# A change to a kernel

A Trainium2 kernel in raw Bass. Each change is traced through the code before it is run; then its result is given, and at the end why.

## The inputs

From the reference program:

~~~python
D_MODEL = 1024
BATCH = 1
SEQ = 1024
DEPTH = 1
N_MIXERS = 2
N_ATTN_LAYERS = (DEPTH + N_MIXERS - 1) // N_MIXERS
N_CONV_LAYERS = DEPTH // N_MIXERS
HEAD_DIM = 64
N_Q_HEADS = D_MODEL // HEAD_DIM
N_KV_HEADS = 4
GQA_GROUP = N_Q_HEADS // N_KV_HEADS
WINDOW = 128
Q_DIM = N_Q_HEADS * HEAD_DIM
KV_DIM = N_KV_HEADS * HEAD_DIM
QKV_DIM = Q_DIM + 2 * KV_DIM
NUM_BUCKETS = 32
MAX_EXACT = NUM_BUCKETS // 2
MAX_DISTANCE = 128
CONV_CHANNELS = D_MODEL
CONV_WIDTH = 31
N_EXPERTS = 32
TOP_K = 4
D_EXPERT = D_MODEL
SWIGLU_LIMIT = 7.0
SWIGLU_ALPHA = 1.702
EXPERT_BLOCK = 128
NORM_EPS = 1e-5
NEG_INF = -1e30
kernel_name = "hybrid_swa_conformer_moe_adaln"
_drawn_inputs = setup_inputs
def setup_inputs(seed: int = 0) -> dict:
    key = jax.random.key(seed)
    ks = jax.random.split(key, 32)
    D, E, F = D_MODEL, N_EXPERTS, D_EXPERT
    nrm = lambda k, shape, s: jax.random.normal(k, shape, jnp.float32) * s
    return {
        "x": nrm(ks[0], (BATCH, SEQ, D), 1.0),
        "c": nrm(ks[1], (BATCH, D), 1.0),
        "w_mod": nrm(ks[2], (DEPTH, D, 6 * D), 0.5 * D ** -0.5),
        "b_mod": nrm(ks[3], (DEPTH, 6 * D), 0.02),
        "norm_mix_g": 1.0 + nrm(ks[4], (DEPTH, D), 0.02),
        "norm_ffn_g": 1.0 + nrm(ks[5], (DEPTH, D), 0.02),
        "attn_w_qkv": nrm(ks[6], (N_ATTN_LAYERS, D, QKV_DIM), D ** -0.5),
        "attn_b_qkv": nrm(ks[7], (N_ATTN_LAYERS, QKV_DIM), 0.02),
        "attn_w_o": nrm(ks[8], (N_ATTN_LAYERS, Q_DIM, D), Q_DIM ** -0.5),
        "attn_b_o": nrm(ks[9], (N_ATTN_LAYERS, D), 0.02),
        "attn_sinks": nrm(ks[10], (N_ATTN_LAYERS, N_Q_HEADS), 0.5),
        "rel_bias_table": nrm(ks[11], (NUM_BUCKETS, N_Q_HEADS), 0.5),
        "conv_w_in": nrm(ks[12], (N_CONV_LAYERS, D, 2 * CONV_CHANNELS), D ** -0.5),
        "conv_b_in": nrm(ks[13], (N_CONV_LAYERS, 2 * CONV_CHANNELS), 0.02),
        "conv_w_dw": nrm(ks[14], (N_CONV_LAYERS, CONV_WIDTH, CONV_CHANNELS), CONV_WIDTH ** -0.5),
        "conv_b_dw": nrm(ks[15], (N_CONV_LAYERS, CONV_CHANNELS), 0.02),
        "conv_ln_g": 1.0 + nrm(ks[16], (N_CONV_LAYERS, CONV_CHANNELS), 0.02),
        "conv_ln_b": nrm(ks[17], (N_CONV_LAYERS, CONV_CHANNELS), 0.02),
        "conv_w_out": nrm(ks[18], (N_CONV_LAYERS, CONV_CHANNELS, D), CONV_CHANNELS ** -0.5),
        "conv_b_out": nrm(ks[19], (N_CONV_LAYERS, D), 0.02),
        "router_w": nrm(ks[20], (DEPTH, D, E), D ** -0.5),
        "router_b": nrm(ks[21], (DEPTH, E), 0.01),
        "moe_w_in": nrm(ks[22], (DEPTH, E, D, 2 * F), D ** -0.5),
        "moe_b_in": nrm(ks[23], (DEPTH, E, 2 * F), 0.02),
        "moe_w_out": nrm(ks[24], (DEPTH, E, F, D), F ** -0.5),
        "moe_b_out": nrm(ks[25], (DEPTH, E, D), 0.02),
        "final_norm_g": 1.0 + nrm(ks[26], (D,), 0.02),
    }
def setup_inputs(seed=0):
    import zlib
    import numpy as np
    out = dict(_drawn_inputs(seed))
    spreads = {}
    factors = {'norm_mix_g': 8.0,
     'norm_ffn_g': 3.404,
     'attn_b_qkv': 6.055,
     'attn_b_o': 5.728,
     'attn_sinks': 59.876,
     'router_b': 21.902,
     'moe_b_in': 8.0,
     'moe_b_out': 41.676,
     'final_norm_g': 7.717}
    for name, (base, spread) in spreads.items():
        noise = np.random.default_rng([zlib.crc32(name.encode()), seed]).standard_normal(out[name].shape)
        drawn = base * np.exp(spread * noise) if base else spread * noise
        out[name] = __import__('jax').numpy.asarray(drawn.astype(out[name].dtype))
    for name, factor in factors.items():
        out[name] = (out[name] * factor).astype(out[name].dtype)
    return out
~~~

## The kernel

This version passes the check below. Parts that the changes do not touch are left out, as marked.

~~~python
import numpy as np
import concourse.bass as bass
from concourse import mybir
from contextlib import ExitStack
P = 128
D = 1024
SEQ = 1024
KT = D // P
TT = SEQ // P
HD = 64
NQ, NKV, GRP = 16, 4, 4
QKV = 1536
NBUCKET = 32
E = 32
# ... lines 15 to 18 left out
UNITS = TT * NKV
# ... lines 20 to 27 left out
PIECE = 4096
NPIECE = 6
NRUN = 4
# ... lines 31 to 34 left out
V_BMOD, V_GMIX, V_GFFN, V_BQKV, V_BO, V_N = 0, 48, 56, 64, 76, 84
# ... lines 36 to 41 left out
    return sum(wide_count if wide(q) else narrow_count for q in range(r))
def turns(r):
    return [(a, 2 if P + 32 * a < WIDTHS[r] else 1, q) for a in range(P // 32) if 32 * a < WIDTHS[r] for q in range(P // 32)]
def program(nc, x, c, w_mod, vecs, w_qkv, w_o, sinks, rel_table, router_w, router_b,
# ... lines 46 to 51 left out
    AX = mybir.AxisListType
    ctx = ExitStack()
    with ctx:
        def sb(name, shape, dt=f32):
            return ctx.enter_context(nc.sbuf_tensor(name, shape, dt))
        def sem(name):
            return ctx.enter_context(nc.semaphore(name))
# ... lines 59 to 64 left out
        ring = sb("ring", [P, NPIECE * PIECE])
        xr = sb("xr", [P, TT, D])
# ... lines 67 to 74 left out
        late = 2 * PIECE
# ... lines 76 to 102 left out
        xn2 = U[:, 0:2048].rearrange("p (b n) -> p b n", b=2)
        h2T = U[:, 2048:4096].rearrange("p (b k n) -> p b k n", b=2, k=KT)
# ... lines 105 to 154 left out
        yg = ring[:, 0:NYG * TOPK * D].rearrange("p (b j n) -> p b j n", b=NYG, j=TOPK)
        outb = ring[:, 16384:18432].rearrange("p (b n) -> p b n", b=2)
        junk3 = ring[:, 18432:19456]
        ident = sb("ident", [P, P])
        ones = sb("ones", [P, P])
# ... lines 160 to 164 left out
        modT = sb("modT", [P, 48])
# ... lines 166 to 169 left out
        Af = sb("Af", [P, KT])
# ... lines 171 to 179 left out
        rstd = sb("rstd", [P, 3 * TT + 2])
# ... lines 181 to 183 left out
        row_w, row_base, row_iota, row_rank = slots[:, 0:E], slots[:, E:2 * E], slots[:, 2 * E:4 * E], slots[:, 4 * E:5 * E]
        experts = vecr[0:1, 0:E].bitcast(i32)
# ... lines 186 to 191 stand in the diff
        e_i = U[:, 15744:15744 + E].bitcast(i32)
        e_f = sb("e_f", [P, E])
# ... lines 194 to 200 left out
        lg = sb("lg", [P, E])
# ... lines 202 to 210 left out
        ps = ctx.enter_context(nc.psum_tensor("ps", [P, 8 * 512], f32))
        def bank(b, n=1):
# ... lines 213 to 219 stand in the diff
        s_v = sem("dve_chain"); s_a = sem("act_chain")
        s_pl = sem("place_row_ready"); s_cs = sem("sigmoid_c"); s_ca = sem("silu_c")
# ... lines 222 to 233 left out
        s_rec = sem("denominators_ready"); s_gt = sem("gated_ready"); s_dg = sem("diag_ready"); s_bc = sem("broadcast_product"); s_gB = sem("gates_broadcast"); s_xb = sem("x_plus_bias")
        s_op = sem("o_product"); s_x1 = sem("x1_ready"); s_sq2 = sem("squares2_done"); s_rstd2 = sem("rstd2_ready"); s_xn2 = sem("xn2_ready")
        s_xnd = [sem(f"xn_stored{b}") for b in range(2)]; s_x2 = sem("xn2_transposed"); s_h2a = sem("h2T_ready")
# ... lines 237 to 245 left out
        s_wl = [sem(f"piece_loaded{p}") for p in range(NPIECE)]
# ... lines 247 to 277 left out
            else:
                eng.wait_ge(s_qa, by_act.index(n) + 1)
# ... lines 280 to 307 stand in the diff
            return bank(1) if n == len(o_parts) - 1 else bank(7 - 2 * (n % 2))
        def q_bank(n):
# ... lines 310 to 312 left out
        def load_piece(eng, e, p, done):
            eng.dma_start(piece(p).rearrange("p (q n) -> p q n", q=NRUN),
                          moe_w[bass.ds(e, 1), p].rearrange("o q p n -> (o p) q n")).then_inc(done, 16)
        def load_runs(eng, e, p, first, end, done):
            eng.dma_start(piece(p).rearrange("p (q n) -> p q n", q=NRUN)[:, first:end, :],
                          moe_w[bass.ds(e, 1), p, first:end].rearrange("o q p n -> (o p) q n")).then_inc(done, 16)
# ... lines 319 to 331 left out
        def _(sp):
# ... lines 333 to 341 left out
            def load_x(t):
                sp.dma_start(xr[:, t, :], x[t * P:(t + 1) * P, :]).then_inc(s_x[t], 16)
# ... lines 344 to 365 left out
            sp.dma_start(bias_rows_d, rowsR.rearrange("h (o n) -> h o n", o=1).to_broadcast([NQ, P, RROW])).then_inc(s_Rd, 16)
# ... lines 367 to 378 left out
            def store_normed(t):
                sp.wait_ge(s_xn2, t + 1)
                sp.dma_start(xn_d[t * P:(t + 1) * P, :], xn2[:, t % 2, :]).then_inc(s_xnd[t % 2], 16)
            def store_x1(t):
                sp.wait_ge(s_x1, parts_to[t])
                sp.dma_start(acc_d[t * P:(t + 1) * P, :], xr[:, t, :]).then_inc(s_x1d, 16)
            sp.wait_ge(s_x1, parts_to[0])
            for b in range(2):
                sp.dma_start(acc_d[SEQ + b * P:SEQ + (b + 1) * P, :], xr[:, 0, :]).then_inc(s_x1d, 16)
            for t in range(TT - 2):
                store_x1(t)
                store_normed(t)
            sp.wait_ge(s_pv, UNITS)
            sp.wait_ge(s_sadd, UNITS)
            mb_v = moe_b.rearrange("(e i v) p -> v e i p", e=E, v=4)
            for v in range(4):
                sp.dma_start(mb4[v * E:(v + 1) * E, :].rearrange("e (i p) -> e i p", p=P), mb_v[v]).then_inc(s_mb, 16)
# ... lines 396 to 403 stand in the diff
                e = sp.value_load(experts[:, r:r + 1], min_val=0, max_val=E - 1)
                for p in range(NPIECE):
                    if r:
# ... lines 407 to 417 stand in the diff
            for t in range(TT):
                sp.dma_start(xr[:, t, :], acc_d[t * P:(t + 1) * P, :]).then_inc(s_x[t], 16)
            for t in range(TT):
                sp.wait_ge(s_ob, t + 1)
                sp.dma_start(out[t * P:(t + 1) * P, :], xr[:, t, :]).then_inc(s_st[t % 2], 16)
# ... lines 423 to 427 left out
            with sp.If(n_more >= 1):
# ... lines 429 to 436 left out
                for t in range(TT):
                    sp.dma_start(xr[:, t, :], acc_d[t * P:(t + 1) * P, :]).then_inc(s_x[t], 16)
# ... lines 439 to 444 left out
        def _(pool):
            pc = [0]
            def link(ins):
                pc[0] += 1
                ins.then_inc(s_p, 1)
                pool.wait_ge(s_p, pc[0])
            pool.memset(mhalf[:, :], -0.5)
            pool.memset(ones[:, :], 1.0)
            pool.memset(cpad, 0.0)
            link(pool.memset(ident[:, :], 0.0))
            pool.iota(places_i, pattern=[[1, IDS]], base=0, channel_multiplier=0)
            pool.affine_select(out=ident[:, :], in_=ident[:, :], compare_op=ALU.not_equal, fill=1.0,
                               base=0, pattern=[[-1, P]], channel_multiplier=1)
            pool.affine_select(out=tri[:, :], in_=ones[:, :], compare_op=ALU.is_gt, fill=0.0,
# ... lines 459 to 462 left out
            def rstd_of(first, n):
                link(pool.tensor_scalar(var[:, first:first + n], ss[:, first:first + n], 1.0 / D, EPS, ALU.mult, ALU.add))
                return pool.tensor_tensor(out=rstd[:, first:first + n], in0=var[:, first:first + n],
                                          in1=mhalf[:, 0:n], op=ALU.pow)
            for t in range(TT):
# ... lines 468 to 470 left out
                pool.tensor_scalar(scale_x[:, t, :], ident[:, :], rstd[:, t:t + 1], None, ALU.mult).then_inc(s_xn, 1)
            pool.wait_ge(s_gB, 1)
            for t in range(TT):
                pool.tensor_tensor(out=xr[:, t, :], in0=xr[:, t, :], in1=gboB, op=ALU.add).then_inc(s_xb, 1)
            for n in range(TT):
                pool.wait_ge(s_sq2, n + 1)
                rstd_of(TT + n, 1).then_inc(s_rstd2, 1)
            for b in range(2):
                pool.wait_ge(s_xnd[b], TT // 2 * 16)
# ... lines 480 to 551 left out
            with pool.If(n_more >= 1):
# ... lines 553 to 566 left out
                with pool.Fori(0, NOVER) as i:
                    with pool.If(i < n_more):
# ... lines 569 to 575 left out
                        pool.indirect_dma_start(out=xg[:, 0, :], out_offset=None, in_=xn_d,
                                                in_offset=bass.IndirectOffsetOnAxis(ap=idx_o, axis=0)).then_inc(s_og, 16)
# ... lines 578 to 590 left out
        def _(act):
            ac = [0]
            def link(ins):
                ac[0] += 1
                ins.then_inc(s_a, 1)
                act.wait_ge(s_a, ac[0])
            act.dma_start(table[:, :], rel_table).then_inc(s_small, 16)
            act.dma_start(bucketR, bucket_rows).then_inc(s_small, 16)
            act.dma_start(fillR, window_fill).then_inc(s_small, 16)
# ... lines 600 to 602 left out
            act.activation(vecT[:, :], bank(6)[:, 0:V_N], ACT.Copy).then_inc(s_vecT, 1)
            def squares(t):
# ... lines 605 to 607 left out
                act.activation(junk1, xr[:, t, :], ACT.Square, accum_out=ss[:, t:t + 1]).then_inc(s_sq, 1)
# ... lines 609 to 622 left out
            act.dma_start(bvB[:, :], vecs.rearrange("r n -> (r n)")[(V_BQKV + 10) * P:(V_BQKV + 12) * P]
                           .partition_broadcast(P)).then_inc(s_bv, 16)
            act.dma_start(sinkB[:, :], sinks.partition_broadcast(P)).then_inc(s_bv, 16)
# ... lines 626 to 628 left out
            def exps(u):
                act.wait_ge(s_nm, u + 1)
                for r in range(GRP):
                    act.activation(scores[:, u % 2, r, P:], scores[:, u % 2, r, P:], ACT.Exp,
                                   bias=negm[:, u % 2, r:r + 1], accum_out=rs[:, u % 2, r:r + 1])
                act.activation(es[:, u % 2, :], dsk[:, u % 2, :], ACT.Exp).then_inc(s_exp, 1)
            def normalise(u):
                act.wait_ge(s_rec, u + 1)
                for r in range(GRP):
                    last = act.activation(scores[:, u % 2, r, P:], scores[:, u % 2, r, P:], ACT.Copy,
                                          scale=rec[:, u % 2, r:r + 1])
                last.then_inc(s_nrm, 1)
            for n in by_act:
                kind, m, h = groups[n]
                act.wait_ge(s_qkv, n + 1)
                if kind == "k":
                    for z in range(2):
                        part = slice(64 * z, 64 * z + 64)
                        last = act.activation(kT[part, 2 * m + z, h * 512:h * 512 + 512], group_bank(n)[part, :], ACT.Identity,
                                              bias=vecT[part, V_BQKV + 8 + m:V_BQKV + 9 + m])
                else:
                    if m == 0:
                        act.wait_ge(s_msum, NMOD)
                    last = act.activation(qT[:, 0, m, :], group_bank(n), ACT.Identity, scale=0.125, bias=bq8[:, m:m + 1])
# ... lines 653 to 659 left out
                elif n == 1:
                    for t in range(5, TT):
                        tile_evacuate(t)
            def attn_evacuate(u):
                b, g = u // NKV, u % NKV
                act.wait_ge(s_pv, u + 1)
                act.activation(attnT[:, 2 * g:2 * g + 2, b * P:(b + 1) * P],
                               bank(6)[:, 0:256].rearrange("p (m n) -> p m n", m=2), ACT.Copy).then_inc(s_at, 1)
            def squares2(t):
                act.wait_ge(s_x1, parts_to[t])
                if t:
                    act.wait_ge(s_sq2, t)
                act.activation(junk2, xr[:, t, :], ACT.Square, accum_out=ss[:, TT + t:TT + t + 1]).then_inc(s_sq2, 1)
            def h2_evacuate(t, h):
# ... lines 674 to 683 stand in the diff
                    act.dma_start(wr[:, :, :], router_w.rearrange("(k p) n -> p k n", p=P)).then_inc(s_router, 16)
                if 1 <= u < UNITS:
# ... lines 686 to 692 stand in the diff
                if u - 1 in q_late:
                    m, z = q_late[u - 1]
                    act.wait_ge(s_qkv, len(groups) + u)
                    act.activation(qT[:, 1, m, z * 256:z * 256 + 256], q_bank(u - 1)[:, 0:256], ACT.Identity, scale=0.125,
                                   bias=bq8[:, m:m + 1])\
# ... lines 698 to 703 stand in the diff
                act.wait_ge(s_xtp, q + 1)
                n = WIDTHS[0]
                for k in (2 * q, 2 * q + 1):
                    at = k % 2 * 256
                    last = act.activation(xT[:, k, 0:n], bank(first_bank[q])[:, at:at + n], ACT.Identity,
                                          scale=Af[:, k:k + 1], bias=modT[:, 24 + k:25 + k])
                last.then_inc(s_xT, 1)
            def rows_scale(r, first, end):
                act.wait_ge(s_xv, r)
                for k in range(first, end):
# ... lines 714 to 718 left out
                    last = act.activation(columns_of(r)[:, k, 0:WIDTHS[r]], rows, ACT.Identity, scale=Af[:, k:k + 1],
                                          bias=modT[:, 24 + k:25 + k])
                if end == KT:
                    last.then_inc(s_xT, 1)
            def final_squares(t):
                act.wait_ge(s_x[t], 32)
                if t:
                    act.wait_ge(s_sq3, t)
                act.activation(junk5, xr[:, t, :], ACT.Square, accum_out=ss[:, 16 + t:17 + t]).then_inc(s_sq3, 1)
            def slot(r):
                n = WIDTHS[r]
                for j in range(8):
                    act.wait_ge(s_gr, r * 8 + j + 1)
                    act.activation(sbuf_[:, j % 2, 0:n], gbuf[:, j % 2, 0:n], ACT.Sigmoid, scale=1.702)\
                        .then_inc(s_sg, 1)
                    if r == E - 1 and j >= 4:
                        final_squares(j - 4)
                    if r % 2 and r + 1 < E:
# ... lines 737 to 748 stand in the diff
            act.wait_ge(s_lg, TT)
            for q in range(0, FIRST_ROUNDS, 2):
# ... lines 751 to 756 left out
            for h in range(2):
                half = slice(h * 512, h * 512 + 512)
                act.wait_ge(s_ye, gathers[LAST_SLOT] + h + 1)
                act.activation(junk5[0:n, half], ysb[0:n, 0, half], ACT.Square, scale=D ** -0.5,
# ... lines 761 to 763 left out
            with act.If(n_more >= 1):
                with act.Fori(0, NOVER) as i:
                    with act.If(i < n_more):
                        act.wait_ge(s_ox, i * 1 + 1)
                        for k in range(KT):
                            last = act.activation(xT[:, k, 0:P], bank(4 + k // 4)[:, k % 4 * P:(k % 4 + 1) * P], ACT.Identity,
                                                  scale=Af[:, k:k + 1], bias=modT[:, 24 + k:25 + k])
                        last.then_inc(s_oxT, 1)
                        for j in range(8):
                            act.wait_ge(s_ogr, i * 8 + j + 1)
                            act.activation(sbuf_[:, j % 2, 0:P], gbuf[:, j % 2, 0:P], ACT.Sigmoid, scale=1.702).then_inc(s_osg, 1)
                        for m in range(8):
                            act.wait_ge(s_omm, i * 16 + 8 + m + 1)
                            act.activation(yT[:, m, 0:P], bank(m % 4)[:, 0:P], ACT.Identity, scale=modT[:, 40 + m:41 + m],
                                           bias=bias_now[:, 16 + m:17 + m]).then_inc(s_ome, 1)
                for t in range(TT):
# ... lines 780 to 782 left out
                    act.activation(junk3, xr[:, t, :], ACT.Square, accum_out=ss[:, 16 + t:17 + t]).then_inc(s_sq3, 1)
        @block.vector
        def _(dve):
            vc = [0]
            def link(ins):
                vc[0] += 1
                ins.then_inc(s_v, 1)
                dve.wait_ge(s_v, vc[0])
# ... lines 791 to 805 left out
            dve.wait_ge(s_small, 48)
# ... lines 807 to 851 left out
            dve.wait_ge(s_bv, 32)
# ... lines 853 to 870 left out
            link(dve.tensor_tensor(out=gbo[:, :], in0=modT[:, 16:24], in1=vecT[:, V_BO:V_BO + 8], op=ALU.mult))
            dve.wait_ge(s_qkv, by_dve[-1] + 1)
            for n in range(2 * KT):
                k = n % KT
                col = modT[:, 16 + k:17 + k] if n < KT else gbo[:, k:k + 1]
                dve.tensor_scalar(diag[:, n, :], ident[:, :], col, None, ALU.mult).then_inc(s_dg, 1)
            link(dve.tensor_tensor(out=key_mask[:, 0, :], in0=tri[:, :], in1=ident[:, :], op=ALU.add))
# ... lines 878 to 883 left out
            def scores_in(u):
# ... lines 885 to 896 left out
                link(dve.tensor_reduce(out=mx[:, u % 2, :], in_=wrapped, axis=AX.X, op=ALU.max))
# ... lines 898 to 901 left out
            def probs_out(u):
# ... lines 903 to 906 left out
                for v in range(2 if u // NKV else 1):
                    last = dve.tensor_tensor(out=probsT[:, u % 2, v, :].rearrange("p (h n) -> p h n", h=GRP), in0=src,
                                             in1=key_mask[:, v:v + 1, :].to_broadcast([P, GRP, P]), op=ALU.mult)
# ... lines 910 to 914 left out
            def o_gate(n):
                _, t, lo, hi = o_parts[n]
                dve.wait_ge(s_op, n + 1)
                if n:
                    dve.wait_ge(s_x1, n)
                dve.tensor_tensor(out=gated[:, 0:hi - lo], in0=o_bank(n)[:, 0:hi - lo], in1=gmB[:, lo:hi], op=ALU.mult).then_inc(s_gt, 1)
            def residual(n):
                _, t, lo, hi = o_parts[n]
                dve.wait_ge(s_gt, n + 1)
                dve.wait_ge(s_xb, t + 1)
                dve.tensor_tensor(out=xr[:, t, lo:hi], in0=xr[:, t, lo:hi], in1=gated[:, 0:hi - lo], op=ALU.add).then_inc(s_x1, 1)
# ... lines 926 to 940 stand in the diff
                link(dve.tensor_copy(here, idx8[:, 0:TOPK]))
                link(dve.tensor_tensor(out=onehot,
                                       in0=here.rearrange("p (j o) -> p j o", o=1).to_broadcast([P, TOPK, E]),
                                       in1=e_f[:, :].rearrange("p (o e) -> p o e", o=1).to_broadcast([P, TOPK, E]),
                                       op=ALU.is_equal))
                dve.tensor_reduce(out=mask[:, t % 2, :], in_=onehot.rearrange("p j e -> p e j"), axis=AX.X,
                                  op=ALU.add).then_inc(s_mask, 1)
            def count(t):
# ... lines 949 to 952 left out
                    dve.tensor_copy(macc[:, 0, :], mask[:, 0, :]).then_inc(s_macc, 1)
                dve.wait_ge(s_macc, t + 1)
# ... lines 955 to 967 stand in the diff
                link(dve.tensor_tensor(out=ohp[:, :, :], in0=onehot,
                                       in1=choice_bank(t)[:, 0:E].rearrange("p (o e) -> p o e", o=1).to_broadcast([P, TOPK, E]),
                                       op=ALU.mult))
                link(dve.tensor_reduce(out=here, in_=ohp[:, :, :], axis=AX.X, op=ALU.add))
# ... lines 972 to 974 left out
            def add_list(t):
                dve.wait_ge(s_list, t + 1)
                src = bank(3)[:, 288:288 + IDS]
                if t:
                    ins = dve.tensor_tensor(out=ids_f, in0=src, in1=ids_f, op=ALU.add)
                else:
                    ins = dve.tensor_copy(ids_f, src)
                ins.then_inc(s_idf, 1)
                dve.wait_ge(s_idf, t + 1)
            scores_in(0)
            for u in range(STEPS):
                if 1 <= u <= UNITS and u - 1 not in waits_late:
                    probs_out(u - 1)
                if u < UNITS and u - 1 not in waits_late:
                    denominators(u)
                if u + 1 < UNITS:
                    scores_in(u + 1)
                if u - 1 in o_at:
                    o_gate(o_at[u - 1])
                    residual(o_at[u - 1])
                if u in place_at:
                    places(place_at[u])
                if u in waits_late:
# ... lines 998 to 1019 stand in the diff
            link(dve.tensor_scalar(keycol4, bank(2)[:, 288:289], float(E), p_e[:, 0:1], ALU.mult, ALU.subtract))
            link(dve.scalar_tensor_tensor(out=junk4, in0=keyrow, scalar=keycol4, in1=ones[:, 0:E], op0=ALU.is_gt, op1=ALU.mult,
# ... lines 1022 to 1024 left out
            add_list(TT - 1)
# ... lines 1026 to 1031 left out
            dve.tensor_tensor(out=perm_diag, in0=perm4.rearrange("p (o e) -> p o e", o=1).to_broadcast([P, 4, E]),
                              in1=in_group.rearrange("p (v o) -> p v o", o=1).to_broadcast([P, 4, E]), op=ALU.mult).then_inc(s_perm, 1)
            link(dve.tensor_tensor(out=gates[:, :, :], in0=top8[:, :, 0:TOPK],
                                   in1=top8[:, :, 0:1].to_broadcast([P, TT, TOPK]), op=ALU.subtract))
# ... lines 1036 to 1059 left out
            link(dve.tensor_tensor(out=biasT[:, 16:24, :], in0=bsrc[:, 16:24, :],
                                   in1=modT[:, 40:48].rearrange("p (n o) -> p n o", o=1).to_broadcast([P, 8, E]), op=ALU.mult))
# ... lines 1062 to 1070 left out
            dve.tensor_scalar(dg[:, 1, :], ident[0:E, 0:E], thrcol, None, ALU.mult)
            dve.tensor_scalar(dg[:, 2, :], ident[0:E, 0:E], ovrcol, None, ALU.mult).then_inc(s_plt, 1)
# ... lines 1073 to 1258 left out
        def _(pe):
            pe.wait_ge(s_const, 1)
            pe.wait_ge(s_vec, 16)
            pe.transpose(bank(6)[:, 0:V_N], vecr[:, :], ident[0:V_N, 0:V_N]).then_inc(s_vT, 1)
# ... lines 1263 to 1302 left out
            pe.wait_ge(s_small, 48)
# ... lines 1304 to 1330 left out
            for n, (kind, m, h) in enumerate(groups):
# ... lines 1332 to 1352 left out
                for piece_n in mod_after.get(n, ()):
                    mod_products(piece_n)
                for b in gates_after.get(n, ()):
                    pe.wait_ge(s_modT, NMOD)
                    pe.wait_ge(s_dg, b + 1)
                    pe.matmul(bank(4, 4)[:, b * P:(b + 1) * P], ones[:, :], diag[:, b, :], start=True, stop=True)\
# ... lines 1359 to 1362 left out
            def probs_transpose(u):
# ... lines 1364 to 1366 left out
                for place in range(GRP):
                    last = pe.transpose(bank(4)[:, place * P:(place + 1) * P], scores[:, u % 2, place, P:], ident[:, :])
# ... lines 1369 to 1383 left out
            def o_product(n):
                _, t, lo, hi = o_parts[n]
                if t == 0:
                    pe.wait_ge(s_wo[lo // 512], 16)
                pe.wait_ge(s_at, 4 * t + 4)
# ... lines 1389 to 1395 stand in the diff
                    last = pe.matmul(o_bank(n)[:, 0:hi - lo], attnT[:, k, t * P:(t + 1) * P], wo[:, k, lo:hi],
                                     start=(k == 0), stop=(k == KT - 1))
                last.then_inc(s_op, 1)
            def q_product(m, z):
                if m or z:
                    pe.wait_ge(s_qa, len(by_act) + 2 * m + z - 1)
                for k in range(KT):
                    last = pe.matmul(q_bank(2 * m + z)[:, 0:256], wq[:, k, m * P:(m + 1) * P], hT[:, k, 512 + z * 256:768 + z * 256],
# ... lines 1404 to 1427 stand in the diff
                last.then_inc(s_lg, 1)
            def ranks(t):
                pe.wait_ge(s_mask, t + 1)
                last = pe.matmul(choice_bank(t)[:, 0:E], tri[:, :], mask[:, t % 2, :], start=True, stop=(t == 0))
                if t:
                    last = pe.matmul(choice_bank(t)[:, 0:E], ones[:, :], macc[:, t - 1, :], start=False, stop=True)
# ... lines 1434 to 1438 left out
                                     start=True, stop=True)
                last.then_inc(s_list, 1)
# ... lines 1441 to 1448 stand in the diff
                if 1 <= u <= UNITS:
                    pv_product(u - 1)
                if u + 2 < UNITS:
                    scores_product(u + 2)
                if u in q_late:
                    q_product(*q_late[u])
                if u in o_at:
# ... lines 1456 to 1472 stand in the diff
            for j in range(TOPK):
                last = pe.matmul(bank(2)[j * E:(j + 1) * E, 288:289], macc[:, TT - 1, :], ones[:, 0:1], start=True, stop=True)
            last.then_inc(s_cnt, 1)
            keep_busy(1)
# ... lines 1477 to 1482 left out
            keep_busy(1)
# ... lines 1484 to 1489 left out
            keep_busy(1)
            pe.wait_ge(s_plt, 1)
            pe.matmul(bank(3)[0:E, 160:161], tri[0:E, 0:E], nbcol, start=True, stop=True)
            pe.matmul(bank(3)[0:1, 161:162], nbcol, ones[0:E, 0:1], start=True, stop=True).then_inc(s_plp, 1)
            keep_busy(2)
            pe.wait_ge(s_plt, 2)
            pe.matmul(bank(3)[:, 192:288], ones[0:E, :], dg.rearrange("p v e -> p (v e)"), start=True, stop=True).then_inc(s_plp, 1)
            pe.wait_ge(s_plt, 3)
            pe.matmul(bank(2)[0:1, 0:64], slotcol, member, start=True, stop=True)
            pe.matmul(bank(2)[0:1, 64:128], ones[0:E, 0:1], places_o, start=True, stop=True).then_inc(s_plp, 1)
            def first_rows_transpose():
                for b, rows in blocks(0):
# ... lines 1502 to 1505 left out
                    for q in range(4):
                        for k in (2 * q, 2 * q + 1):
                            last = pe.transpose(bank(first_bank[q])[:, k % 2 * 256 + b * P:k % 2 * 256 + b * P + P],
                                                xg[:, b, k * P:(k + 1) * P], ident[:, :])
                        if b:
                            last.then_inc(s_xtp, 1)
            def last_rows_back(h):
                r, n = LAST_SLOT, WIDTHS[LAST_SLOT]
                pe.wait_ge(s_me, r * 8 + 4 * h + 4)
                for m in range(4 * h, 4 * h + 4):
                    last = pe.transpose(bank(h)[0:n, (m % 4) * P:(m % 4 + 1) * P], yT[:, m, 0:n], ident[:, :])
                last.then_inc(s_ytp, 1)
            def slot(r):
# ... lines 1519 to 1527 left out
                for j in range(8):
                    if r == 0 and j == 0:
                        pe.wait_ge(s_wl[0], 16)
                    elif j % 2 == 0:
                        pe.wait_ge(s_wl[j // 2], loads_of(r, j // 2))
                    if r or j >= 4:
# ... lines 1534 to 1540 stand in the diff
                def down_product(m, k):
                    w = piece(4 + m // 4).rearrange("p (k n) -> p k n", k=KT)
                    for lo, hi in parts:
# ... lines 1544 to 1546 left out
                pe.wait_ge(s_wl[4], loads_of(r, 4))
# ... lines 1548 to 1560 left out
                pe.wait_ge(s_wl[5], loads_of(r, 5))
# ... lines 1562 to 1568 left out
            keep_busy(1)
# ... lines 1570 to 1576 left out
            with pe.If(n_more >= 1):
                pe.wait_ge(s_lst, 32)
                pe.sem_inc(s_ofree, 1)
                with pe.Fori(0, NOVER) as i:
                    with pe.If(i < n_more):
                        pe.wait_ge(s_og, i * 16 + 16)
                        for k in range(KT):
                            last = pe.transpose(bank(4 + k // 4)[:, k % 4 * P:(k % 4 + 1) * P], xg[:, 0, k * P:(k + 1) * P],
                                                ident[:, :])
# ... lines 1586 to 1630 left out
def kernel(x, c, w_mod, b_mod, norm_mix_g, norm_ffn_g, attn_w_qkv, attn_b_qkv, attn_w_o, attn_b_o,
# ... lines 1632 to 1639 left out
    ins = {
# ... lines 1641 to 1646 left out
        "moe_b": np.concatenate([np.asarray(moe_b_in)[0].reshape(E, 16, P), np.asarray(moe_b_out)[0].reshape(E, 8, P)],
                                axis=1).reshape(E * 24, P),
# ... lines 1649 to 1662 left out
~~~

## The check

Each version is built for the chip and then run in the instruction-level simulator with its race detector on. The run must end, and the outputs must be finite and agree with the reference within bounds. A version can fail by a data race, a semaphore race, a deadlock, NaN or inf, wrong values, a read of memory that it has not written, or a refusal by the build. The simulator fills memory that was never written with NaN and refuses most reads of bytes that still belong to an earlier tile.

## Change 1, to the kernel above

~~~diff
--- before.py
+++ after.py
@@ -186,6 +186,8 @@
         n_over = vecr[0:1, E:E + 1].bitcast(i32)
         brB = sb("brB", [P, E])
         wr = sb("wr", [P, KT, E])
+        wr_shift = sb("wr_shift", [P, E])
+        wr_parts = ring[:, late + 2304:late + 2560].rearrange("p (k e) -> p k e", k=KT)
         places_i = U[:, 15488:15488 + IDS].bitcast(i32)
         zeros_o = xg[:, 0, 0:256].bitcast(u32)
         tok_i = sb("tok_i", [P, TT], i32)
@@ -213,7 +215,7 @@
             return ps[:, 512 * b:512 * (b + n)]
         s_c = sem("c_loaded"); s_vec = sem("vecs_loaded")
         s_x = [sem(f"x_loaded{t}") for t in range(TT)]
-        s_small = sem("bias_inputs_loaded"); s_bv = sem("v_bias_and_sinks_loaded"); s_router = sem("router_loaded")
+        s_small = sem("bias_inputs_loaded"); s_bv = sem("v_bias_and_sinks_loaded"); s_router = sem("router_loaded"); s_wr = sem("router_operands_by_dve")
         s_mod = [sem(f"mod_piece_loaded{b}") for b in range(4)]
         s_msum = sem("mod_summed"); s_modmm = sem("mod_product"); s_modT = sem("modT_ready")
         s_wkv = sem("wkv_loaded"); s_wq = sem("wq_loaded"); s_const = sem("constants_ready"); s_p = sem("pool_chain")
@@ -280,28 +282,31 @@
         def o_start(t):
             return max(2 * KT + 2 * t, 4 * (t + 1) + 1)
         q_late = {n: (n // 2, n % 2) for n in range(2 * KT)}
+        LAST = TT - 1
         o_parts = []
         for t in range(TT):
             o_parts.append((o_start(t), t, 0, 512))
-            if t + 1 < TT and o_start(t + 1) > o_start(t) + 2:
+            if t == LAST or o_start(t + 1) > o_start(t) + 2:
                 o_parts += [(o_start(t) + 1, t, 512, 768), (o_start(t) + 2, t, 768, D)]
             else:
                 o_parts.append((o_start(t) + 1, t, 512, D))
         o_at = {part[0]: n for n, part in enumerate(o_parts)}
         parts_to = [sum(part[1] <= t for part in o_parts) for t in range(TT)]
         normed = {o_start(t) + 3: t for t in range(TT)}
-        x2_half = {o_start(t) + 4 + h: (t, h) for t in range(TT) for h in range(2) if (t, h) != (TT - 1, 1)}
-        logit_at = {o_start(t) + 6: t for t in range(TT - 1)}
-        choose_at = {o_start(t) + 7: t for t in range(TT)}
-        rank_at = {o_start(t) + 7: t for t in range(TT)}
-        place_at = {o_start(t) + 8: t for t in range(TT)}
-        STEPS = o_start(TT - 1) + 10
-        waits_late = {u for u in range(1, UNITS) if u in choose_at or u in place_at or u in normed}
+        norm_at = {o_start(t) + 4: t for t in range(LAST)}
+        x2_half = {o_start(t) + 2 + (t == LAST - 2) + h: (t, h) for t in range(LAST) for h in range(2)}
+        x2_half[o_start(LAST) + 1], x2_half[o_start(LAST) + 3] = (LAST, 0), (LAST, 1)
+        logit_step = [o_start(t) + (5 if t < LAST - 1 else 4 if t < LAST else 3) for t in range(TT)]
+        logit_at = {logit_step[t]: t for t in range(TT)}
+        choose_at = {logit_step[t] + 1: t for t in range(TT)}
+        rank_at = {logit_step[t] + 1: t for t in range(TT)}
+        place_at = {logit_step[t] + 2: t for t in range(TT)}
+        STEPS = logit_step[LAST] + 3
+        waits_late = {u for u in range(1, UNITS) if u in choose_at or u in place_at or u in norm_at}
         def lists_before(t):
-            return sum(u < o_start(t) + 6 for u in place_at)
+            return sum(u < logit_step[t] for u in place_at)
         def ranks_before(t):
-            return sum(u < o_start(t) + 6 for u in rank_at)
-        LAST = TT - 1
+            return sum(u < logit_step[t] for u in rank_at)
         def choice_bank(t):
             return bank(0) if t == LAST else bank(3)
         def o_bank(n):
@@ -396,8 +401,8 @@
             sp.dma_start(fgB, final_g.partition_broadcast(P)).then_inc(s_late, 16)
             sp.dma_start(slots, slot_table.partition_broadcast(P)).then_inc(s_late, 16)
             store_normed(TT - 2)
+            store_x1(TT - 2)
             store_normed(TT - 1)
-            store_x1(TT - 2)
             store_x1(TT - 1)
             sp.wait_ge(s_row, 1)
             for r in range(E):
@@ -407,11 +412,11 @@
                         spread = wide(r) and not wide(r - 1)
                         sp.wait_ge(s_mm, (r - 1) * 16 + (steps_spread if spread else steps_to)[p])
                     if r == 0 and p == 0:
-                        load_runs(sp, e, 0, 0, 3, s_wl[0])
+                        load_runs(sp, e, 0, 0, 1, s_wl[0])
+                        sp.wait_ge(s_wl[0], 16)
                         sp.wait_ge(s_g0, 16)
+                        load_runs(sp, e, 0, 1, NRUN, s_wl[0])
                         sp.wait_ge(s_g, gathers[1] * 16 - 16)
-                        sp.wait_ge(s_wl[0], 16)
-                        load_runs(sp, e, 0, 3, NRUN, s_wl[0])
                     else:
                         load_piece(sp, e, p, s_wl[p])
             sp.wait_ge(s_sout, gathers[E - 1] * 16)
@@ -674,10 +679,7 @@
                 act.wait_ge(s_x2, 2 * t + h + 1)
                 if t >= 2 and h == 0:
                     act.wait_ge(s_lg, t - 1)
-                for k in range(4 * h, 4 * h + 4):
-                    last = act.activation(h2T[:, t % 2, k, :], bank(2)[:, (k % 4) * P:(k % 4 + 1) * P], ACT.Identity,
-                                          scale=Af[:, k:k + 1], bias=modT[:, 24 + k:25 + k])
-                last.then_inc(s_h2a, 1)
+                act.activation(h2T[:, t % 2, 4 * h:4 * h + 4, :].rearrange("p k n -> p (k n)"), bank(2), ACT.Copy).then_inc(s_h2a, 1)
             for u in range(STEPS):
                 if u == 4:
                     act.dma_start(brB[:, :], router_b.partition_broadcast(P)).then_inc(s_router, 16)
@@ -686,7 +688,7 @@
                     normalise(u)
                 if 2 <= u <= UNITS + 1:
                     attn_evacuate(u - 2)
-                if u - 1 in x2_half:
+                if u - 1 in x2_half and x2_half[u - 1] != (LAST, 1):
                     h2_evacuate(*x2_half[u - 1])
                 if u + 1 < UNITS:
                     exps(u + 1)
@@ -698,6 +700,9 @@
                         .then_inc(s_qa, 1)
                 if u in normed:
                     squares2(normed[u])
+            act.wait_ge(s_rstd2, TT)
+            act.wait_ge(s_xnd[LAST % 2], 16 * (LAST // 2))
+            act.activation(xn2[:, LAST % 2, :], xr[:, LAST, :], ACT.Identity, scale=rstd[:, TT + LAST:TT + LAST + 1]).then_inc(s_xn2, 1)
             act.wait_ge(s_lv, 1)
             act.activation(gates[:, :, :], gates[:, :, :], ACT.Exp).then_inc(s_ge, 1)
             def first_rows_evacuate(q):
@@ -737,12 +742,11 @@
                         rows_scale(r + 1, j, j + 1)
                 if r % 2 == 0:
                     rows_scale(r + 1, 0, KT)
-                if r == E - 1:
-                    for t in range(4, TT):
-                        final_squares(t)
                 if r:
                     act.wait_ge(s_yt, r)
                 for m in range(8):
+                    if r == E - 1 and m >= 4:
+                        final_squares(m)
                     act.wait_ge(s_mm, r * 16 + 8 + m + 1)
                     act.activation(yT[:, m, 0:n], bank(4 + m % 4)[:, 0:n], ACT.Identity, scale=modT[:, 40 + m:41 + m],
                                    bias=biasT[:, 16 + m, r:r + 1]).then_inc(s_me, 1)
@@ -926,15 +930,16 @@
             def norm2(t):
                 dve.wait_ge(s_rstd2, t + 1)
                 if t >= 2:
-                    dve.wait_ge(s_x2, 2 * (t - 1))
                     dve.wait_ge(s_xnd[t % 2], 16 * (t // 2))
                 dve.tensor_scalar(xn2[:, t % 2, :], xr[:, t, :], rstd[:, TT + t:TT + t + 1], None, ALU.mult)\
                     .then_inc(s_xn2, 1)
             def choose(t):
                 dve.wait_ge(s_lg, t + 1)
                 if t == 0:
-                    dve.wait_ge(s_router, 32)
-                link(dve.tensor_tensor(out=lg[:, :], in0=choice_bank(t)[:, 0:E], in1=brB[:, :], op=ALU.add))
+                    link(dve.tensor_tensor(out=brB[:, :], in0=bank(3)[:, 64:64 + E], in1=brB[:, :], op=ALU.add))
+                dve.wait_ge(s_rstd2, t + 1)
+                link(dve.scalar_tensor_tensor(out=lg[:, :], in0=choice_bank(t)[:, 0:E], scalar=rstd[:, TT + t:TT + t + 1],
+                                              in1=brB[:, :], op0=ALU.mult, op1=ALU.add))
                 link(dve.max(out=top8[:, t, :], in_=lg[:, :]))
                 link(dve.max_index(out=idx8[:, :], in_max=top8[:, t, :], in_values=lg[:, :]))
                 here = eidx[:, t * TOPK:(t + 1) * TOPK]
@@ -955,13 +960,17 @@
                 if t:
                     dve.wait_ge(s_list, t)
                 link(dve.tensor_scalar(token_of, onehot, token_f[:, t:t + 1], None, ALU.mult))
+            def scale_router():
+                dve.wait_ge(s_router, 32)
+                link(dve.tensor_tensor(out=wr_parts, in0=wr[:, :, :],
+                                       in1=modT[:, 24:32].rearrange("p (k o) -> p k o", o=1).to_broadcast([P, KT, E]), op=ALU.mult))
+                link(dve.tensor_reduce(out=wr_shift[:, :], in_=wr_parts.rearrange("p k e -> p e k"), axis=AX.X, op=ALU.add))
+                dve.tensor_tensor(out=wr[:, :, :], in0=wr[:, :, :],
+                                  in1=Af[:, :].rearrange("p (k o) -> p k o", o=1).to_broadcast([P, KT, E]), op=ALU.mult).then_inc(s_wr, 1)
             def last_half():
                 dve.wait_ge(s_x2, 2 * TT)
                 dve.wait_ge(s_lg, LAST - 1)
-                for k in range(4, 8):
-                    last = dve.tensor_scalar(h2T[:, LAST % 2, k, :], bank(4)[:, (k % 4) * P:(k % 4 + 1) * P],
-                                             Af[:, k:k + 1], modT[:, 24 + k:25 + k], ALU.mult, ALU.add)
-                last.then_inc(s_h2a, 1)
+                dve.tensor_copy(h2T[:, LAST % 2, 4:8, :].rearrange("p k n -> p (k n)"), bank(4)).then_inc(s_wr, 1)
             def places(t):
                 here = destf[:, t * TOPK:(t + 1) * TOPK]
                 dve.wait_ge(s_rank, t + 1)
@@ -998,22 +1007,19 @@
                     probs_out(u)
                     if u + 1 < UNITS:
                         denominators(u + 1)
-                if u in normed and normed[u] == LAST:
+                if u == logit_step[0] - 1:
+                    scale_router()
+                if u in norm_at:
+                    norm2(norm_at[u])
+                if u - 1 in place_at and place_at[u - 1] < LAST:
+                    add_list(place_at[u - 1])
+                if u in x2_half and x2_half[u] == (LAST, 1):
+                    last_half()
                     link(dve.tensor_scalar(in_group, e_f[:, 0:4], float(E), p_e[:, 0:1], ALU.mult, ALU.add))
                     link(dve.tensor_scalar(in_group, in_group, p_f[:, 0:1], None, ALU.is_equal))
+                if u in choose_at:
                     choose(choose_at[u])
-                if u in normed:
-                    norm2(normed[u])
-                if u in place_at and place_at[u] == LAST - 1:
-                    choose(LAST)
-                if u in place_at and place_at[u] < LAST:
-                    add_list(place_at[u])
-                if u in choose_at:
-                    if choose_at[u] < LAST - 1:
-                        choose(choose_at[u])
                     count(choose_at[u])
-                if u in normed and normed[u] == LAST:
-                    last_half()
             dve.wait_ge(s_cnt, 1)
             cnt_row, cnt_col = bank(2)[:, 256:256 + E], bank(2)[0:E, 288:289]
             dve.scalar_tensor_tensor(out=keyrow, in0=cnt_row, scalar=float(E), in1=e_f[:, :], op0=ALU.mult, op1=ALU.subtract)
@@ -1389,7 +1395,7 @@
                 if n == len(o_parts) - 1:
                     pe.wait_ge(s_sadd, UNITS)
                 elif n >= 2:
-                    pe.wait_ge(s_gt, n if t == LAST else n - 1)
+                    pe.wait_ge(s_gt, n - 1)
                 elif n == 0:
                     pe.wait_ge(s_qa, len(by_act) + 2 * KT)
                 for k in range(KT):
@@ -1404,24 +1410,25 @@
                                      start=(k == 0), stop=(k == KT - 1))
                 last.then_inc(s_qkv, 1)
             def xn2_transpose(t, h):
-                pe.wait_ge(s_xn2, t + 1)
+                pe.wait_ge(s_x1, parts_to[t] if h else o_at[o_start(t)] + 1)
                 if (t or h) and (t, h) != (LAST, 1):
                     pe.wait_ge(s_h2a, 2 * t + h)
                 for k in range(4):
                     last = pe.transpose(bank(4 if (t, h) == (LAST, 1) else 2)[:, k * P:(k + 1) * P],
-                                        xn2[:, t % 2, (4 * h + k) * P:(4 * h + k + 1) * P], ident[:, :])
+                                        xr[:, t, (4 * h + k) * P:(4 * h + k + 1) * P], ident[:, :])
                 last.then_inc(s_x2, 1)
             def logits(t):
-                pe.wait_ge(s_h2a, 2 * t + 2)
-                if t == LAST:
-                    pe.wait_ge(s_xn2, TT)
-                elif lists_before(t):
+                pe.wait_ge(s_h2a, 2 * t + (1 if t == LAST else 2))
+                if t < LAST and lists_before(t):
                     pe.wait_ge(s_idf, lists_before(t))
                 if 0 < t < LAST:
                     pe.wait_ge(s_dest, ranks_before(t))
                 if t == 0:
-                    pe.wait_ge(s_router, 32)
+                    pe.wait_ge(s_wr, 1)
+                    pe.matmul(bank(3)[:, 64:64 + E], ones[:, :], wr_shift[:, :], start=True, stop=True)
                 for k in range(KT):
+                    if t == LAST and k == 4:
+                        pe.wait_ge(s_wr, 2)
                     for lo, hi in QUERY_HALVES:
                         last = pe.matmul(bank(0 if t == LAST else 3)[lo:hi, 0:E], h2T[:, t % 2, k, lo:hi], wr[:, k, :],
                                          start=(k == 0), stop=(k == KT - 1))
@@ -1441,8 +1448,6 @@
             def keep_busy(n):
                 for _ in range(n):
                     pe.matmul(bank(5), ident[:, :], U[:, 8192:8704], start=True, stop=True)
-            busy_logits = {LAST - 1: 1}
-            busy_ranks = {LAST - 2: 1, LAST - 1: 2, LAST: 2}
             for u in range(STEPS):
                 if u < UNITS:
                     probs_transpose(u)
@@ -1456,17 +1461,13 @@
                     o_product(o_at[u])
                 if u in x2_half:
                     xn2_transpose(*x2_half[u])
-                    if x2_half[u] == (LAST, 0):
-                        xn2_transpose(LAST, 1)
-                        keep_busy(2)
-                        logits(LAST)
                 if u in logit_at:
-                    keep_busy(busy_logits.get(logit_at[u], 0))
                     logits(logit_at[u])
-                if u in place_at and place_at[u] < TT - 1:
+                if u in place_at and place_at[u] < LAST:
                     lists(place_at[u])
                 if u in rank_at:
-                    keep_busy(busy_ranks.get(rank_at[u], 0))
+                    if rank_at[u] == LAST:
+                        keep_busy(1)
                     ranks(rank_at[u])
             pe.wait_ge(s_macc, TT)
             pe.matmul(bank(2)[:, 256:256 + E], ones[:, :], macc[:, TT - 1, :], start=True, stop=True)
@@ -1534,7 +1535,7 @@
                         pe.wait_ge(s_je, r * 8 + j - 3)
                     for s in range(2):
                         for k in range(KT):
-                            if r == 0 and j == 0 and k == 6:
+                            if r == 0 and j == 0 and s == 0 and k == 2:
                                 pe.wait_ge(s_wl[0], 32)
                             last = up_product(j, s, k)
                     last.then_inc(s_mm, 1)
~~~

### Trace

1. The main hunks in order:
   - `wr_shift` ([P,32] f32, 128 bytes per partition) and `wr_parts` (ring columns 10496 to 10752) are added.
   - Semaphore `s_wr` is added.
   - The step tables are rebuilt.
   - SP swaps `store_x1(6)` and `store_normed(7)`, and piece 0 now loads as runs 0:1 then 1:4.
   - `h2_evacuate` becomes one Copy of bank 2.
   - ACT skips half (7,1) and writes `xn2` for tile 7.
   - `final_squares(4..7)` moves into the m loop.
   - `norm2` loses its `s_x2` wait, and `choose` applies rstd and a folded bias.
   - `scale_router` is new, `last_half` copies bank 4, and the DVE loop is reordered.
   - PE transposes `xr`, `logits` adds a shift product, and several `keep_busy` calls go.
   - The piece 0 wait moves to s=0, k=2.

2. Tables.
   - `o_start` = 16,18,20,22,24,26,29,33. Parts run at steps 16 to 31 and 33, 34, 35, so there are 19, and `parts_to` = 2,4,6,8,10,13,16,19.
   - `normed` = 19,21,23,25,27,29,32,36, and `norm_at` = 20,22,24,26,28,30,33.
   - `x2_half`: tiles 0 to 4 at 18 to 27, tile 5 at 29 and 30, tile 6 at 31 and 32, tile 7 at 34 and 36.
   - `logit_step` = 21,23,25,27,29,31,33,36. Choose and rank come one step later, place two later, and STEPS = 39.
   - No key collides, and place 38 lies inside the loop.

3. Is the algebra the same? The old logits were (x·rstd·Af + shift)·W + b. The new ones are rstd·(x·(Af·W)) + (shift·W + b). `scale_router` forms `wr_parts` = W·shift from the unscaled `wr`, sums over k per partition, and only then scales `wr`. `ones` sums the partitions into bank 3 columns 64:96. `choose(0)` adds that to `brB` once, under `if t == 0`. `choose` then does mult by rstd and add `brB`. Equal up to fp32 rounding.

4. Are the new operands ready?
   - `scale_router` at DVE step 20 waits `s_router` 32, covering both `brB` and `wr`. Its first two instructions are linked and the third increments `s_wr`. `logits(0)` at PE step 21 waits `s_wr` 1 before reading `wr_shift` and `wr`.
   - `choose` waits `s_rstd2 >= t+1` before using the column that Pool wrote.
   - Each DVE instruction has at most one PSUM tensor, and all operands start at partition 0.
   - Writers of `Af` and other tenants of ring 10496 to 10752 are in left-out lines. Ring piece 2 is reloaded only after `s_row`, so the visible tenant follows.

5. Does the shift product survive in bank 3? `logits(0)` starts groups at columns 0:E afterwards. By the Trainium skill's PSUM page, a first matmul clears bits, not data, in its bank and quadrants; the shift group is already closed. `choose(0)` reads columns 64:96 after `s_lg` 1, and `ranks(0)` waits for its mask.

6. Transposes of `xr`: are both halves written? (0,0) waits `s_x1 >= 1`, (0,1) waits 2. (5,0) waits `o_at[26]+1` = 11 and (5,1) waits 13. (6,0) waits 14, (6,1) 16, (7,0) 17, (7,1) 19. Part `lo:hi` covers 0:512 first, and the later counts cover 512:1024. Bank 2 reuse waits `s_h2a >= 2t+h`; for (7,0) that is 14, which ACT reaches with (6,1). The waits cover the bytes read.

7. h2T slots: `h2_evacuate(t,0)` waits `s_lg >= t-1`. For t=2 that is `logits(0)`, and for t=7 `logits(5)` at step 31. `last_half` waits `s_lg >= 6` and `s_x2 >= 16`. PE waits `s_h2a` 15, then `s_wr` 2 at k=4. `s_h2a` now has only ACT increments, and `s_wr` only DVE ones. Clean.

8. Bank 4 for (7,1): `probs_out(31)` is called in the late block of DVE step 31. PE's wait for `s_x1` 19 is met by the DVE residual of step 36, so earlier bank 4 reads are finished. Bank 0 for `logits(7)` is free because `o_product(18)` waited `s_sadd` 32.

9. O banks: part 16 uses bank 7, 17 uses bank 5, 18 uses bank 1. Parts 16 and 17 wait `s_gt` 15 and 16, exactly two parts back. `keep_busy(1)` at step 37 writes bank 5 after PE saw `s_x1` 19, so the gate read of part 17 is done. No bank conflict.

10. Bank 3 with the later `add_list`: at PE step 23 `logits(1)` waits `s_dest` 1, then `lists(0)` follows. DVE step 24 runs `add_list(0)`, which waits for that list, and then `choose(1)` reads bank 3. `ranks(1)` waits for the mask from that choose. `logits(2)` has `lists_before` = 1, supplied at DVE 24. `logits(6)` has 5, supplied by `add_list(4)` at DVE 32. `add_list(5)` at 34 precedes `choose(6)`. `add_list(6)` at 36 overlaps only PE work in banks 4 and 0. Ordered.

11. Deadlock? At PE step 32 (6,1) needs the DVE residual of step 32, which precedes `choose(5)` and needs only `s_op` 16 from PE 31. At PE 33 `logits(6)` needs `places(5)`, early in DVE 33, fed by PE 32 ranks, and `s_h2a` 14 from ACT 33. At step 36: residual(18), PE (7,1), `last_half`, second half of the logits; `add_list(6)` needs `lists(6)` of PE 35. In late step 20, DVE's `denominators(21)` needs ACT `exps(21)`, whose preceding evacuation needs PE 19. No cycle.

12. xn2: the removed `s_x2` wait guarded a PE read that is gone. `norm2(6)` waits `s_xnd[0]` 48 (tiles 0, 2, 4). ACT's tile 7 waits `s_xnd[1]` 48 (tiles 1, 3, 5), all stored in SP's loop. Could ACT's increment stand in for DVE's seventh in `store_normed(6)`? ACT waits `s_rstd2` 8, which needs `squares2(7)`, hence `s_x1` 19 from DVE step 36, while `norm2(6)` is at DVE step 33. The Trainium skill's PSUM page calls the VectorE queue strict FIFO, so the seventh increment comes first, with linked DVE work in between.

13. Weights: run 0 gives `s_wl[0]` 16, and SP waits 16 before issuing runs 1:4, reaching 32. The old code held three runs for k below 6, so a run holds two k values, and waiting at s=0, k=2 fits; later s and j follow in PE order. The total stays 32 for `loads_of`. Run 3 now loads before the `s_g` wait. Any earlier tenant of ring 3072 to 4096 is unseen, though runs 0 to 2 already loaded before that wait.

14. `final_squares(4..7)` wait `s_x[t]` 32, from loads SP issues in the same batch as tiles 0 to 3, which are already consumed at j>=4. The order of `s_sq3` is kept. The `junk5` placement is not printed. The `xr` reload follows SP waits on `s_mm`, after PE's transposes.

15. Nothing printed fails. The riskiest new access is PE reading `xr` directly while DVE writes the other half, closed by `pe.wait_ge(s_x1, parts_to[t] if h else o_at[o_start(t)] + 1)`. Residual risk lies in unseen ring tenants and the two-engine `s_xn2`. A pass is forecast.

Verdict before the run: it passes the check (chance of passing: 77 in 100).

### Result

The version passed the check. It also gave the right result on a Trainium2 chip.

## Why change 1 passed

A near version failed with a semaphore race:

~~~text
SemaphoreRace: DVE (I-6256) increments semaphore 175:h2T_ready from 15 to 16 and is not ordered after PE (I-11684)'s wait for it >= 15, which can be met by Activation (I-3403) (incremented it to 15) and also by this update: on hardware the wait may pass after either.
~~~

From that version to this one:

~~~diff
--- before.py
+++ after.py
@@ -216,5 +216,5 @@
         s_c = sem("c_loaded"); s_vec = sem("vecs_loaded")
         s_x = [sem(f"x_loaded{t}") for t in range(TT)]
-        s_small = sem("bias_inputs_loaded"); s_bv = sem("v_bias_and_sinks_loaded"); s_router = sem("router_loaded"); s_wr = sem("router_scaled")
+        s_small = sem("bias_inputs_loaded"); s_bv = sem("v_bias_and_sinks_loaded"); s_router = sem("router_loaded"); s_wr = sem("router_operands_by_dve")
         s_mod = [sem(f"mod_piece_loaded{b}") for b in range(4)]
         s_msum = sem("mod_summed"); s_modmm = sem("mod_product"); s_modT = sem("modT_ready")
@@ -971,5 +971,5 @@
                 dve.wait_ge(s_x2, 2 * TT)
                 dve.wait_ge(s_lg, LAST - 1)
-                dve.tensor_copy(h2T[:, LAST % 2, 4:8, :].rearrange("p k n -> p (k n)"), bank(4)).then_inc(s_h2a, 1)
+                dve.tensor_copy(h2T[:, LAST % 2, 4:8, :].rearrange("p k n -> p (k n)"), bank(4)).then_inc(s_wr, 1)
             def places(t):
                 here = destf[:, t * TOPK:(t + 1) * TOPK]
@@ -1429,5 +1429,5 @@
                 for k in range(KT):
                     if t == LAST and k == 4:
-                        pe.wait_ge(s_h2a, 2 * t + 2)
+                        pe.wait_ge(s_wr, 2)
                     for lo, hi in QUERY_HALVES:
                         last = pe.matmul(bank(0 if t == LAST else 3)[lo:hi, 0:E], h2T[:, t % 2, k, lo:hi], wr[:, k, :],
~~~

The place most likely to break is `logits(LAST)`, which now starts on half of its `h2T` columns. Half (7,0) is copied by ACT and half (7,1) by DVE in `last_half`. PE waits `s_h2a` for `2 * t + 1` = 15, then `s_wr` for 2 at `k == 4`.

The near version let `last_half` increment `s_h2a` too. `last_half` waits for `s_x2` 16 and `s_lg` 6. Transpose (7,1) is exempt from the `s_h2a` wait, so nothing orders ACT's copy of (7,0) before DVE's increment. Count 15 could then come from DVE while k blocks 0 to 3 were uncopied. The message names this pair: DVE (I-6256) against PE (I-11684)'s wait for 15, which Activation (I-3403) was meant to meet. The deciding rule is the message's: a wait must not be open to an unordered second increment.

With `.then_inc(s_wr, 1)` in `last_half`, only ACT raises `s_h2a`. DVE supplies both `s_wr` counts: `scale_router` gives 1, and the second follows `s_lg` 6, so it comes after PE's wait for 1 in `logits(0)`.

The kernel before the change also had both engines on `s_h2a`. Its single wait for `2 * t + 2` = 16 needed both increments, so their order did not matter.

The trace in hindsight. The forecast was right. Step 7 decided it: it separated the waits for 15 and 2 and noted that `s_h2a` has only ACT increments and `s_wr` only DVE ones. It did not show that DVE's second `s_wr` increment follows PE's wait for 1; `s_lg` 6 does that. Step 12 correctly cleared another two-engine semaphore, `s_xn2`. Steps 4, 13 and 14 left ring tenants and the `junk5` placement to unprinted lines, and step 11 assumed what `denominators` waits for; the simulator pass and the correct chip run show no failure there.

To carry over. When a wait for all of a semaphore's increments is split into an earlier wait for some of them, check that no other engine can supply that lower count first; here the DVE-produced half was given a semaphore apart from ACT's.
